# A change to a kernel

A Trainium2 kernel in raw Bass. Each change is traced through the code before it is run; then its result is given, and at the end why.

## The inputs

From the reference program:

~~~python
D_MODEL = 1024
BATCH = 1
SEQ = 512
DEPTH = 2
HEAD_DIM = 64
BLOCK = 128
A_Q_HEADS = 8
A_KV_HEADS = 2
A_WINDOW = 128
B_Q_HEADS = 8
B_KV_HEADS = 2
CMP_LEN = 32
CMP_STRIDE = 16
CMP_HIDDEN = 128
SLC_LEN = 64
N_SLC = 16
N_LOCAL_SLC = 2
B_WINDOW = 512
D_FF = 2816
CONV_WIDTH = 3
ROPE_THETA = 10000.0
EPS = 1e-6
TINY = 1e-30
A_WIDTH = A_Q_HEADS * HEAD_DIM
A_KV_WIDTH = A_KV_HEADS * HEAD_DIM
B_WIDTH = B_Q_HEADS * HEAD_DIM
B_KV_WIDTH = B_KV_HEADS * HEAD_DIM
N_NSA_GATES = 3 * B_Q_HEADS
IN_SIZES = (A_WIDTH, A_KV_WIDTH, A_KV_WIDTH,
            B_WIDTH, B_KV_WIDTH, B_KV_WIDTH, B_KV_WIDTH, B_KV_WIDTH, B_KV_WIDTH, B_KV_WIDTH,
            N_NSA_GATES, D_MODEL, D_MODEL)
IN_COLS = sum(IN_SIZES)
SSM_HEAD_DIM = 64
SSM_HEADS = D_MODEL // SSM_HEAD_DIM
SSM_WIDTH = SSM_HEADS * SSM_HEAD_DIM
SSM_GROUPS = 2
SSM_STATE = 128
SSM_CONV = 7
SSM_CHUNK = 128
ATTN_HEAD_DIM = 64
ATTN_HEADS = D_MODEL // ATTN_HEAD_DIM
ATTN_KV_HEADS = ATTN_HEADS // 4
WINDOW = 128
def setup_inputs(seed=0):
    out = dict(first_inputs(seed))
    for name, value in second_inputs(seed + 1).items():
        if name != "x":
            out[name + "_2"] = value
    return out
def setup_inputs(seed=0):
    import zlib
    import numpy as np
    out = dict(_drawn_inputs(seed))
    spreads = {}
    factors = {'cmp_b1': 3.645,
     'ffn_conv_b': 4.15,
     'conv_b_2': 8.0,
     'd_skip_2': 2.67,
     'attn_sink_2': 8.0,
     'ffn_conv_b_2': 8.0,
     'rel_bias_2': 2.743}
    for name, (base, spread) in spreads.items():
        noise = np.random.default_rng([zlib.crc32(name.encode()), seed]).standard_normal(out[name].shape)
        drawn = base * np.exp(spread * noise) if base else spread * noise
        out[name] = __import__('jax').numpy.asarray(drawn.astype(out[name].dtype))
    for name, factor in factors.items():
        out[name] = (out[name] * factor).astype(out[name].dtype)
    return out
~~~

## The kernel

This version passes the check below. Parts that the changes do not touch are left out, as marked.

~~~python
from contextlib import ExitStack
import concourse.bass as bass
import numpy as np
from concourse import mybir
F32 = mybir.dt.float32
F32R = mybir.dt.float32r
I32 = mybir.dt.int32
ALU = mybir.AluOpType
ACT = mybir.ActivationFunctionType
AX = mybir.AxisListType
P = 128
S = 512
NB = S // P
D = 1024
DT = D // P
HD = 64
# ... lines 17 to 31 left out
N_SLOTS = N_TILES + 1
# ... lines 33 to 42 left out
class Stage:
    def __init__(self, sem, name, known):
        self.sem, self.name, self.known = sem, name, known
        self.count, self.i, self.per, self.layer = 0, 0, 0, 0
    def begin(self, layer):
        self.layer, self.count = layer * self.known.get((self.name, "total"), 1), 0
    def end(self):
        self.known[self.name, "total"] = self.count
    def tick(self):
        self.count += 1
        return self.sem, 1
    def so_far(self):
# ... lines 55 to 60 stand in the diff
def rolled(eng, n, body, stages, peel=0):
    starts = [s.count for s in stages]
    for s, start in zip(stages, starts):
        s.per = s.known.get((s.name, "per", start), 1)
    for i in range(peel):
        for s, start in zip(stages, starts):
            s.count = start
            s.i = i
        body(i)
    with eng.Fori(peel, n) as i:
        for s, start in zip(stages, starts):
            s.count, s.i = start, i
        body(i)
    for s, start in zip(stages, starts):
        per = s.count - start
        s.known[s.name, "per", start] = per
# ... lines 77 to 83 stand in the diff
PAR1 = 16 * 5
SSD = [(d, c if d == 0 else NB - 1 - c, g) for d in range(2) for c in range(NB) for g in range(2)]
def first_chunk(d, c):
    return c == (0 if d == 0 else NB - 1)
def last_chunk(d, c):
    return c == (NB - 1 if d == 0 else 0)
# ... lines 90 to 95 left out
def build(nc, a, known):
    with ExitStack() as ctx:
        sems = {n: ctx.enter_context(nc.semaphore(n)) for n in STAGES}
        st = {n: Stage(s, n, known) for n, s in sems.items()}
        def norm_stages(name):
            return {k: Stage(ctx.enter_context(nc.semaphore(f"{name}_{k}")), f"{name}_{k}", known)
                    for k in ("sq", "pe", "rs", "dve", "hi")}
        norm = {n: norm_stages(n) for n in ("pre1", "post1", "fpre1", "fpost1", "pre2", "grp2", "fpre2", "last")}
        sem = {n: ctx.enter_context(nc.semaphore(n)) for n in
               ("raw0", "raw1", "w_split", "tile_used", "consts", "x_in", "par1", "par2", "v_out", "v_in", "y_out", "layer_done",
                "slot_taken", "scores_seen", "swapped")}
# ... lines 107 to 113 left out
        HH = fixed("HH", [P, DT, S], F32R)
        HL = fixed("HL", [P, DT, S], F32R)
# ... lines 116 to 133 left out
        def reg(name, kb, shape, dt=F32, base=None):
            return nc.alloc_sbuf_tensor_at(name, shape, dt, offset=(region if base is None else base) + int(kb * 1024))
# ... lines 136 to 144 left out
        G = reg("G", 36, [P, 16, S])
        W1C = reg("W1C", 36, [P, 2, 16, P])
        NP1 = reg("NP1", 68, [P, 8, S])
# ... lines 148 to 150 left out
        PTS1 = reg("PTS1", 84, [P, 2, S])
# ... lines 152 to 171 left out
        XBC = reg("XBC", 0, [P, 12, S])
        Z = reg("Z", 24, [P, DT, S])
        Q2 = reg("Q2", 40, [P, DT, S])
        K2 = reg("K2", 56, [P, 2, S])
        V2 = reg("V2", 60, [P, NB, 2 * P])
        BIAS = reg("BIAS", 64, [P, 16, 3 * P])
        NP2 = reg("NP2", 88, [P, 8, S])
# ... lines 179 to 186 stand in the diff
        A2 = reg("A2", 76, [P, 2, 8, P])
        MM = reg("MM", 84, [P, 2, 8, P])
        CE = reg("CE", 92, [P, 2, 8, P])
# ... lines 190 to 216 left out
        B = [ctx.enter_context(nc.psum_tensor(f"bank{k}", [P, S], F32)) for k in range(8)]
        def used(ph, l, n):
            return l * N_SLOTS + (ph * DEPTH * N_SLOTS + CREDIT + n + 1)
        def ready(ph, l, n):
            return l * (2 * N_SLOTS) + (ph * DEPTH * N_SLOTS + CREDIT + n + 1) * 2
        def units1():
            out = []
            for i in range(NB):
                for mm in (0, 2):
                    bs = [b for b in (i - 1, i) if b >= 0]
                    mask = BAND[:, (2 - len(bs)) * P:2 * P]
                    out.append(dict(i=i, sink=mm * 2, gate=None, first=mm == 0, last=mm == 2, dst=QA, t0=0, units=[
                        dict(q=QA, t=mm + u // 2, g=u % 2, k=K3[:, 2, :], v=V3[:, 2], vo=0, bs=bs, mask=mask,
                             cmp=None, start=True, stop=True) for u in range(4)]))
            for i in range(NB):
                for m in range(4):
                    bs = list(range(i + 1))
                    mask = CAUS[:, (NB - 1 - i) * P:S]
                    out.append(dict(i=i, sink=None, gate=m * 4, first=m == 0, last=m == 3, dst=QB, t0=0, units=[
                        dict(q=QB, t=m, g=u % 2, k=K3[:, u // 2, :], v=V3[:, u // 2], vo=0, bs=bs, mask=mask,
                             cmp=(u % 2, m) if u < 2 else None, start=u < 2, stop=u >= 2) for u in range(4)]))
            return out
        def units2():
            out = []
            for i in range(NB):
                for tp in range(4):
                    bs = [b for b in (i - 1, i, i + 1) if 0 <= b < NB]
                    j0 = (bs[0] - i + 1) * P
                    us = []
                    for u in range(4):
                        t, g = 2 * tp + u // 2, u % 2
                        kt = t // 4
                        us.append(dict(q=Q2, t=t, g=g, k=K2[:, kt, :], v=V2, vo=kt * P, bs=bs,
                                       mask=BIAS[:, t * 2 + g, j0:j0 + len(bs) * P], cmp=None, start=True, stop=True))
                    out.append(dict(i=i, sink=tp * 4, gate=None, first=tp % 2 == 0, last=tp % 2 == 1, dst=Q2,
                                    t0=4 * (tp // 2), units=us))
# ... lines 253 to 259 stand in the diff
            def scores(b, u):
                un = batches[b]["units"][u]
                i, g = batches[b]["i"], un["g"]
# ... lines 263 to 267 left out
            def turn(b, u):
                un = batches[b]["units"][u]
                pe.wait_ge(*dv.at(l, ("scaled", b, u)))
# ... lines 271 to 278 left out
            def values(b, u):
# ... lines 280 to 289 left out
                for x, kb in enumerate(un["bs"]):
                    last = nc.tensor.matmul(o, un["v"][:, kb, un["vo"] + g * HD:un["vo"] + (g + 1) * HD],
                                            PTS[:, u % 2, x * P:(x + 1) * P],
# ... lines 293 to 298 left out
            prev = None
            for b in range(len(batches)):
                for u in range(4):
# ... lines 302 to 313 stand in the diff
            def exps(b, u):
                w = len(batches[b]["units"][u]["bs"]) * P
                k = (b % 2) * 4 + u
                act.wait_ge(*dv.at(l, ("scored", b, u)))
                nc.scalar.activation(NPb[:, k, :w], NPb[:, k, :w], ACT.Exp, bias=MINS[:, k:k + 1], scale=-1.0,
                                     accum_out=SUMS[:, k:k + 1]).then_inc(*me.tick())
                me.mark(("exp", b, u))
                if u == 3 and batches[b]["sink"] is not None:
                    k = (b % 2) * 4
                    act.wait_ge(*dv.at(l, ("sink", b)))
                    nc.scalar.activation(ES[:, k:k + 4], TS[:, k:k + 4], ACT.Exp).then_inc(*me.tick())
                    me.mark(("sinkexp", b))
            def copy(b, u):
                w = len(batches[b]["units"][u]["bs"]) * P
                act.wait_ge(*pe.at(l, ("t", b, u)))
                if (b, u) > (0, 1):
                    pb, pu = (b, u - 2) if u >= 2 else (b - 1, u + 2)
                    act.wait_ge(*pe.at(l, ("v", pb, pu)))
                nc.scalar.activation(PTS[:, u % 2, :w], B[PTB][:, :w], ACT.Copy).then_inc(*me.tick())
                me.mark(("copied", b, u))
            def outputs(b):
                act.wait_ge(*pe.at(l, ("v", b, 3)))
                bt = batches[b]
                dst = bt["dst"][:, bt["t0"]:bt["t0"] + 4, bt["i"] * P:(bt["i"] + 1) * P]
                nc.scalar.activation(dst, B[OB][:, :].rearrange("p (t q) -> p t q", t=4),
                                     ACT.Copy).then_inc(*me.tick())
                me.mark(("out", b))
            for u in range(4):
                exps(0, u)
            for b in range(nb):
                for u in range(4):
                    copy(b, u)
                    if u == 0 and b and batches[b - 1]["last"]:
# ... lines 347 to 355 stand in the diff
            nb = len(batches)
            def scored(b, u):
                bt = batches[b]
# ... lines 359 to 366 left out
                nc.vector.tensor_tensor_reduce(NPb[:, k, :w], B[SB[u]][:, :w], un["mask"], -SCALE, init, ALU.add,
                                               ALU.min, MINS[:, k:k + 1]).then_inc(*me.tick())
                me.mark(("scored", b, u))
                if u == 3 and bt["sink"] is not None:
                    k = (b % 2) * 4
                    dve.wait_ge(*me.so_far())
# ... lines 373 to 377 left out
            def weights(b):
                bt, k = batches[b], (b % 2) * 4
                r = RR[:, k:k + 4]
                if bt["sink"] is not None:
                    dve.wait_ge(*ac.at(l, ("sinkexp", b)))
                    nc.vector.tensor_tensor(r, SUMS[:, k:k + 4], ES[:, k:k + 4], ALU.add).then_inc(*me.tick())
# ... lines 384 to 386 left out
                dve.wait_ge(*me.so_far())
                nc.vector.reciprocal(r, r).then_inc(*me.tick())
                if bt["gate"] is not None:
                    dve.wait_ge(*me.so_far())
                    nc.vector.tensor_tensor(r, r, GT[:, bt["i"], bt["gate"]:bt["gate"] + 4],
                                            ALU.mult).then_inc(*me.tick())
                dve.wait_ge(*me.so_far())
# ... lines 394 to 401 left out
            for b in range(nb):
# ... lines 403 to 409 left out
                if more:
                    scored(b + 1, 1)
                scaled(b, 3)
# ... lines 413 to 418 stand in the diff
            N = norm[n]
            if not part:
                N["sq"].begin(l)
                N["rs"].begin(l)
            for t, src in enumerate(tiles):
                waits(t)
                if t >= 2:
                    act.wait_ge(*N["pe"].at(l, (part, t - 2)))
                elif part:
                    act.wait_ge(*N["pe"].at(l, (part - 1, len(tiles) - 2 + t)))
                nc.scalar.activation(SQ[:, t % 2, :], src, ACT.Square).then_inc(*N["sq"].tick())
                N["sq"].mark((part, t))
            act.wait_ge(*N["pe"].at(l, (part, len(tiles) - 1)))
            if part:
                act.wait_ge(*N["dve"].at(l, ("ri", part - 1)))
            nc.scalar.activation(RS[:, :], B[NBANK][:, :], ACT.Sqrt, bias=EPSB,
                                 scale=scale).then_inc(*N["rs"].tick())
# ... lines 436 to 439 left out
        def norm_pe(pe, l, n, count, parts=1):
            N = norm[n]
            N["pe"].begin(l)
            for part in range(parts):
                for t in range(count):
                    pe.wait_ge(*N["sq"].at(l, (part, t)))
                    if part and t == 0:
                        pe.wait_ge(*N["rs"].at(l, part - 1))
                    nc.tensor.matmul(B[NBANK][:, :], MEAN, SQ[:, t % 2, :], start=t == 0,
                                     stop=t == count - 1).then_inc(*N["pe"].tick())
                    N["pe"].mark((part, t))
            N["pe"].end()
        def norm_ri(dve, l, n, part=0):
            N = norm[n]
# ... lines 454 to 457 left out
        def split_dve(dve, l, n, tiles, gains, lows, his, part=0):
            N = norm[n]
# ... lines 460 to 473 left out
        def split_act(act, l, n, his, part=0):
            N = norm[n]
# ... lines 476 to 490 left out
                sp.wait_ge(sem["w_split"], ready(ph, l, n - 2))
# ... lines 492 to 506 left out
        def _(pool):
            pool.sem_inc(sem["w_split"], 2 * CREDIT)
            def split(ph, l, n, slot, width, more=0):
                per = [N_SLOTS // 2, N_SLOTS // 2 - 1][slot]
                pool.wait_ge(sem[f"raw{slot}"], l * (16 * per) + loads(ph, per, n, slot))
                pool.wait_ge(sem["tile_used"], used(ph, l, n - 2))
                pool.sem_inc(sem["slot_taken"], 1)
                nc.gpsimd.tensor_scalar(flat(WH, slot)[:, 0:width], RAW[:, slot, 0:width], 1.0, 1.0, ALU.mult,
                                        ALU.mult).then_inc(sem["w_split"], 1)
                pool.wait_ge(sem["w_split"], ready(ph, l, n) - 1)
                nc.gpsimd.tensor_tensor(flat(WL, slot)[:, 0:width], RAW[:, slot, 0:width],
                                        flat(WH, slot)[:, 0:width].bitcast(F32),
                                        ALU.subtract).then_inc(sem["w_split"], 1 + more)
# ... lines 520 to 536 left out
        def _(pe):
            pe.sem_inc(sem["tile_used"], CREDIT)
            def product(out, slot, wk, xh, xl, ks, start, stop):
                n = len(ks)
                for j, k in enumerate(ks):
                    for p, (w, x) in enumerate(((WH, xh), (WH, xl), (WL, xh))):
                        last = nc.tensor.matmul(out, w[:, slot, wk + j, :], x[:, k, :],
                                                start=start and j == 0 and p == 0, stop=stop and j == n - 1 and p == 2)
                return last
# ... lines 546 to 551 stand in the diff
                    pe.wait_ge(*norm[N]["dve"].at(l, ("low", 0, k)))
                    last = product(B[0][:, :], 0 if N.startswith("pre") else T_UP % 2, k, xh, xl, [k], k == 0, k == 7)
                last.then_inc(sem["tile_used"], 1)
            def up(ph, l, N, ac, dv):
                def body(i):
                    for j in range(4):
                        n = i * 4 + (T_UP + j)
                        if isinstance(i, int) and j == 0:
                            first_tile(ph, l, N, HH, HL)
                            continue
                        if not isinstance(i, int):
                            pe.wait_ge(*dv.at(l, ("read", j), i - 1))
                        tile(ph, l, n, (T_UP + j) % 2, j, HH, HL)
                rolled(pe, FT // 2, body, [], peel=1)
            def down_all(ph, l, st_g, st_read):
                pe.wait_ge(*st_g.at(l, ("low", 1), FT // 2 - 1))
                n = DT // 2
                def body(i, first=False, last=False):
                    for m in range(2):
# ... lines 571 to 574 left out
                        pe.wait_ge(sem["w_split"], ready(ph, l, n0 + 1))
                        product(B[m][:, :], 1 - T_DOWN % 2, 0, GH, GL, list(range(KD, FT)), False, True)\
                            .then_inc(sem["tile_used"], 2 if last and m == 1 else 1)
# ... lines 578 to 588 left out
            with pe.Fori(0, DEPTH) as l:
                norm_pe(pe, l, "pre1", DT)
                me, ac, dv = st["in1_pe"], st["in1_act"], st["in1_dve"]
                me.begin(l)
                def post(n):
                    p = POST.index(n)
                    bank = 6 + p % 2
# ... lines 596 to 667 left out
                post(16)
                cmp_turn(3)
                me.end()
# ... lines 671 to 685 stand in the diff
                        n = i * 2 + (T_BR + j)
                        slot = (T_BR + j) % 2
                        if not isinstance(i, int):
                            pe.wait_ge(*st["br_dve"].at(l, ("read", j), i - 1))
                        pe.wait_ge(sem["w_split"], ready(0, l, n))
                        product(B[2 * j][:, :], slot, 0, HH, HL, [0, 1, 2, 3], True, True)
                        product(B[2 * j + 1][:, :], slot, 4, HH, HL, [4, 5, 6, 7], True, True)\
                            .then_inc(sem["tile_used"], 1)
                rolled(pe, 4, branches, [], peel=1)
# ... lines 695 to 707 left out
            with pe.Fori(0, DEPTH) as l:
                norm_pe(pe, l, "pre2", DT)
                me, ac, dv = st["in2_pe"], st["in2_act"], st["in2_dve"]
                me.begin(l)
                def post2(n):
                    p = POST2.index(n)
                    pe.wait_ge(*ac.at(l, ("copied", n)))
                    if p >= 2:
                        pe.wait_ge(*dv.at(l, ("read", POST2[p - 2])))
# ... lines 717 to 721 left out
                for n in range(13):
# ... lines 723 to 727 left out
                    tile(1, l, n, n % 2, n % 2, HH, HL)
# ... lines 729 to 734 left out
                def xbc(i):
                    for j in range(2):
                        if not isinstance(i, int):
# ... lines 738 to 755 stand in the diff
                    for b in range(NB):
                        last = nc.tensor.transpose(B[x % 2][:, b * P:(b + 1) * P], XBC[:, x, b * P:(b + 1) * P], ID)
                    last.then_inc(*me.tick())
                    me.mark(x)
                me.end()
                me, ac, dv = st["ssd_pe"], st["ssd_act"], st["ssd_dve"]
                me.begin(l)
                pe.wait_ge(*st["tok_act"].at(l, 9))
                def decays(x):
# ... lines 765 to 767 left out
                    pe.wait_ge(*dv.at(l, ("a2", x)))
# ... lines 769 to 832 left out
                        pe.wait_ge(sem["w_split"], ready(1, l, n + 1))
                        product(B[m][:, :], 1 - T_OUT2 % 2, 0, HH, HL, list(range(8)), False, True)\
                            .then_inc(sem["tile_used"], 1)
# ... lines 836 to 841 left out
        def _(act):
# ... lines 843 to 856 left out
            def up_act(l, ph, conv_both):
                me, dv = st[f"up{ph + 1}_act"], st[f"up{ph + 1}_dve"]
                me.begin(l)
                def body(i):
                    for q in range(2):
                        for j in (2 * q, 2 * q + 1):
                            n = i * 4 + (T_UP + j)
                            act.wait_ge(sem["tile_used"], used(ph, l, n))
# ... lines 865 to 872 left out
                            if conv_both or j % 2 == 0:
                                nc.scalar.activation(CV[:, j, :], B[j][:, :], ACT.Identity, bias=b,
                                                     scale=w).then_inc(*me.tick())
# ... lines 876 to 888 left out
            with act.Fori(0, DEPTH) as l:
# ... lines 890 to 901 left out
                me, pe, dv = st["in1_act"], st["in1_pe"], st["in1_dve"]
# ... lines 903 to 932 left out
                def cmp_copy(i):
                    act.wait_ge(*cpe.at(l, ("t", i)))
                    nc.scalar.activation(PCT[:, i, :, :].rearrange("p g q -> p (g q)"), B[4 + i % 2][:, 0:2 * P],
                                         ACT.Copy).then_inc(*cm.tick())
                    cm.mark(("pct", i))
                for n in range(17):
# ... lines 939 to 946 left out
                    act.wait_ge(sem["tile_used"], used(0, l, n))
                    src = B[n % 2][:, :]
                    if n in POST:
                        p = POST.index(n)
                        if p >= 2:
                            act.wait_ge(*pe.at(l, ("post", POST[p - 2])))
                            act.wait_ge(*dv.at(l, ("read", POST[p - 2])))
                    if 9 <= n <= 12:
                        nc.scalar.activation(QR[:, n - 9, :], src, ACT.Copy).then_inc(*me.tick())
                    elif n in (6, 7):
                        nc.scalar.activation(CB[:, n - 6, :], src, ACT.Copy).then_inc(*me.tick())
                    elif n == 8:
                        nc.scalar.activation(STG[:, p % 2, :], src, ACT.Tanh, scale=0.5).then_inc(*me.tick())
                    else:
                        nc.scalar.activation(STG[:, p % 2, :], src, ACT.Copy).then_inc(*me.tick())
                    me.mark(("copied", n))
                    if n == 7:
                        swap()
                cmp_copy(2)
                cmp_exp(3)
# ... lines 967 to 985 stand in the diff
                    me.mark(("hi", t))
                me.end()
                me, dv = st["br_act"], st["br_dve"]
                me.begin(l)
                def mixed(i):
                    for j in range(2):
                        act.wait_ge(*dv.at(l, ("sum", j), i))
                        nc.scalar.activation(MXH[:, i * 2 + j, :], U1[:, j, :], ACT.Copy,
                                             scale=0.5).then_inc(*me.tick())
                        me.mark(("hi", j))
                rolled(act, 4, mixed, [me])
# ... lines 997 to 999 left out
                def out1(i):
                    for j in range(2):
                        act.wait_ge(sem["tile_used"], used(0, l, i * 2 + (T_OUT1 + j)))
                        nc.scalar.activation(Y1[:, i * 2 + j, :], B[j][:, :], ACT.Copy).then_inc(*me.tick())
# ... lines 1004 to 1020 left out
                        act.wait_ge(sem["tile_used"], used(0, l, i * 4 + (T_DOWN + 2 * m + 1)))
# ... lines 1022 to 1029 left out
            with act.Fori(0, DEPTH) as l:
# ... lines 1031 to 1041 left out
                me, pe, dv = st["in2_act"], st["in2_pe"], st["in2_dve"]
# ... lines 1043 to 1046 left out
                for n in range(13):
                    act.wait_ge(sem["tile_used"], used(1, l, n))
# ... lines 1049 to 1053 left out
                    if n < 2:
                        nc.scalar.activation(K2[:, n, :], src, ACT.Copy).then_inc(*me.tick())
                    elif n < 4:
                        nc.scalar.activation(STG2[:, p % 2, :], src, ACT.Copy).then_inc(*me.tick())
                    elif n < 12:
                        nc.scalar.activation(Q2[:, n - 4, :], src, ACT.Copy).then_inc(*me.tick())
# ... lines 1060 to 1063 left out
                act.wait_ge(*dv.at(l, "nabs"))
                nc.scalar.activation(DTMP[:, 1, :], DTMP[:, 1, :], ACT.Exp).then_inc(*me.tick())
                me.mark("e")
# ... lines 1067 to 1103 stand in the diff
                    act.wait_ge(*pe.at(l, x))
                    dst = XT[:, :, x * P:(x + 1) * P] if x < 8 else BT[:, :, (x - 8) * P:(x - 7) * P]
                    nc.scalar.activation(dst, B[x % 2][:, :].rearrange("p (b c) -> p b c", b=NB),
                                         ACT.Copy).then_inc(*me.tick())
                    me.mark(x)
                me.end()
                me, pe, dv = st["ssd_act"], st["ssd_pe"], st["ssd_dve"]
                me.begin(l)
                for x, (d, c, g) in enumerate(SSD):
# ... lines 1113 to 1120 left out
                    if keep:
                        act.wait_ge(*pe.at(l, ("dcs", x)))
                        if x >= 2 and x - 2 in KEEPS:
                            act.wait_ge(*dv.at(l, ("dsx", x - 2)))
# ... lines 1125 to 1135 left out
                act.wait_ge(*st["ssd_dve"].at(l, ("y", 15)))
                for t in range(8):
                    nc.scalar.activation(HH[:, t, :], Q2[:, t, :], ACT.Copy).then_inc(*me.tick())
# ... lines 1139 to 1141 left out
                for part in range(2):
                    norm_act(act, l, "grp2", [XBC[:, 4 * part + t, :] for t in range(4)],
                             lambda t, part=part: act.wait_ge(*st["ysplit_dve"].at(l, ("z", 4 * part + t))),
                             scale=2.0, part=part)
# ... lines 1146 to 1161 left out
        def _(dve):
# ... lines 1163 to 1217 left out
                            dve.wait_ge(sem["tile_used"], used(ph, l, i * 4 + (T_UP + 2 * q + 1)))
# ... lines 1219 to 1230 left out
            with dve.Fori(0, DEPTH) as l:
                N = norm["pre1"]
# ... lines 1233 to 1279 left out
                def c_scaled(i):
# ... lines 1281 to 1287 left out
                    dve.wait_ge(*cm.so_far())
                    V.reciprocal(sm, sm).then_inc(*cm.tick())
                    dve.wait_ge(*cm.so_far())
                    V.tensor_tensor(sm, sm, GT[:, i, 16:24], ALU.mult).then_inc(*cm.tick())
                    dve.wait_ge(*cm.so_far())
                    V.tensor_tensor(n, n, sm.unsqueeze(2).broadcast_to([P, 8, 32]), ALU.mult).then_inc(*cm.tick())
                    cm.mark(("scaled", i))
                for n in POST:
# ... lines 1296 to 1303 left out
                    if n == 8:
                        dve.wait_ge(*pe.at(l, ("post", n)))
                        V.tensor_scalar(GT[:, :, :], ps[:, :].rearrange("p (b c) -> p b c", b=NB)[:, :, 0:32],
                                        0.5, 0.5, ALU.mult, ALU.add).then_inc(*me.tick())
# ... lines 1308 to 1312 left out
                    dve.wait_ge(*me.so_far())
# ... lines 1314 to 1316 left out
                    me.mark(("read", n))
                    dve.wait_ge(*me.so_far())
                    V.tensor_tensor(dst, T1[:, p % 2, :], T2[:, p % 2, :], ALU.add).then_inc(*me.tick())
                    if n in (12, 13, 14, 15):
                        c_scored(n - 12)
                        c_scaled(n - 12)
# ... lines 1323 to 1329 stand in the diff
                    src = QA[:, t, :] if t < 4 else QB[:, t - 4, :]
                    dve.wait_ge(*ac.at(l, ("hi", t)))
                    V.tensor_tensor(HL[:, t, :], src, HH[:, t, :].bitcast(F32), ALU.subtract).then_inc(*me.tick())
                    me.mark(("low", t))
                me.end()
# ... lines 1335 to 1341 stand in the diff
                        if not isinstance(i, int):
                            dve.wait_ge(*ac.at(l, ("hi", j), i - 1))
                            dve.wait_ge(*me.so_far())
                        m = i * 2 + j
                        V.scalar_tensor_tensor(U1[:, j, :], G[:, m, :], 1.0, B[2 * j][:, :], ALU.add,
                                               ALU.mult).then_inc(*me.tick())
                        V.scalar_tensor_tensor(U2[:, j, :], G[:, m + 8, :], 1.0, B[2 * j + 1][:, :], ALU.add,
                                               ALU.mult).then_inc(*me.tick())
                        me.mark(("read", j))
                        dve.wait_ge(*me.so_far())
                        V.tensor_tensor(U1[:, j, :], U1[:, j, :], U2[:, j, :], ALU.add).then_inc(*me.tick())
# ... lines 1353 to 1359 left out
                def add_norm(n, Yb, gains):
                    N = norm[n]["dve"]
                    N.begin(l)
                    norm_ri(dve, l, n)
                    for t in range(DT):
                        V.scalar_tensor_tensor(Yb[:, t, :], Yb[:, t, :], gains[t], RI[:, :], ALU.mult,
                                               ALU.mult).then_inc(*N.tick())
                        dve.wait_ge(*N.so_far())
                        V.tensor_tensor(X[:, t, :], X[:, t, :], Yb[:, t, :], ALU.add).then_inc(*N.tick())
# ... lines 1369 to 1380 left out
            with dve.Fori(0, DEPTH) as l:
# ... lines 1382 to 1418 left out
                s(V.tensor_tensor(ADT[:, :, :], DTK[:, :, :], AROW.unsqueeze(1).broadcast_to([P, NB, 32]), ALU.mult))
                me.end()
                me, ac = st["conv_dve"], st["conv_act"]
                me.begin(l)
                dve.wait_ge(*st["in2_dve"].so_far())
                def conv(i):
                    for j in range(2):
# ... lines 1426 to 1428 left out
                        for k in (0, 1, 2, 4, 5, 6):
                            d = 3 - k
                            lo, hi = max(d, 0), S + min(d, 0)
# ... lines 1432 to 1459 stand in the diff
                def w():
                    dve.wait_ge(*me.so_far())
                def spread(x):
# ... lines 1463 to 1507 left out
                def results(x):
# ... lines 1509 to 1513 left out
                    if d == 0:
                        for t in range(4):
                            yt = XBC[:, 4 * g + t, ts]
                            V.scalar_tensor_tensor(yt, yt, P2[:, DSK + 4 * g + t, :], B[6][:, t * P:(t + 1) * P],
                                                   ALU.mult, ALU.add).then_inc(*me.tick())
                    else:
                        yt = XBC[:, 4 * g:4 * g + 4, ts]
                        V.tensor_tensor(yt, yt, B[6][:, :].rearrange("p (t l) -> p t l", t=4),
                                        ALU.add).then_inc(*me.tick())
                    me.mark(("y", x))
                    if keep:
# ... lines 1525 to 1528 left out
                        if off:
# ... lines 1530 to 1532 left out
                            V.tensor_tensor(hst, hst, b7, ALU.add).then_inc(*me.tick())
# ... lines 1534 to 1541 left out
                    if x:
                        results(x - 1)
                results(len(SSD) - 1)
                me.end()
# ... lines 1546 to 1553 stand in the diff
                    V.tensor_tensor(HL[:, t, :], Q2[:, t, :], HH[:, t, :].bitcast(F32),
                                    ALU.subtract).then_inc(*me.tick())
                    me.mark(("low", t))
                me.end()
                norm["grp2"]["dve"].begin(l)
                for part in range(2):
                    norm_ri(dve, l, "grp2", part)
                    split_dve(dve, l, "grp2", [XBC[:, 4 * part + t, :] for t in range(4)], gain2(NS)[4 * part:],
                              [YML[:, 4 * part + t, :] for t in range(4)], [YMH[:, 4 * part + t, :] for t in range(4)],
                              part=part)
# ... lines 1564 to 1566 left out
                def out2(i):
                    for m in range(2):
                        dve.wait_ge(sem["tile_used"], used(1, l, i * 4 + (T_OUT2 + 2 * m + 1)))
                        V.tensor_tensor(X[:, i * 2 + m, :], X[:, i * 2 + m, :], B[m][:, :],
                                        ALU.add).then_inc(*me.tick())
# ... lines 1572 to 1582 left out
                def down2(i):
                    for m in range(2):
                        dve.wait_ge(sem["tile_used"], used(1, l, i * 4 + (T_DOWN + 2 * m + 1)))
                        V.tensor_tensor(X[:, i * 2 + m, :], X[:, i * 2 + m, :], B[m][:, :],
                                        ALU.add).then_inc(*me.tick())
# ... lines 1588 to 1592 left out
            N = norm["last"]["dve"]
# ... lines 1594 to 1601 left out
def constants():
# ... lines 1603 to 1624 left out
    half = HD // 2
# ... lines 1626 to 1637 left out
def tiles(w, cols):
# ... lines 1639 to 1648 left out
def lay_out(x):
# ... lines 1650 to 1653 left out
    half = lambda w: w.reshape(w.shape[0] // P, P, w.shape[1] // P, P)
# ... lines 1655 to 1658 left out
    at = np.cumsum([0, 512, 128, 128, 512, 128, 128, 128, 128, 128, 128, 24, 1024, 1024])
    qa, ka, va, qb, kcb, vcb, ksb, vsb, kwb, vwb, gn, ga, gb = (np.arange(at[k], at[k + 1]) for k in range(13))
    gate = [gn[(g * 4 + m) * 3 + 1 + kind] for m in range(4) for kind in range(2) for g in range(2)]
    gate += [gn[(g * 4 + m) * 3] for g in range(2) for m in range(4)]
    for l in range(DEPTH):
        w = x["w_in"][l]
        parts = [tiles(w, np.concatenate([ksb, kwb, ka, vsb, vwb, va, kcb, vcb])), tiles(pad_cols(w[:, gate]), None),
# ... lines 1666 to 1682 left out
        parts = [tiles(w, np.concatenate([k, v, q[pair2]])), tiles(pad_cols(w[:, dt]), None),
# ... lines 1684 to 1699 left out
    ins.update(wide0=np.stack(wide[0]), wide1=np.stack(wide[1]), deep0=np.stack(deep[0]), deep1=np.stack(deep[1]),
               p1=np.stack(p1), p2=np.stack(p2), w1c=np.stack([np.stack(w) for w in w1c]), w2c=np.stack(w2c))
    return {k: np.ascontiguousarray(v) for k, v in ins.items()}
def program(ins, new_bass):
    known = {}
# ... lines 1705 to 1710 left out
        before = dict(known)
# ... lines 1712 to 1722 left out
~~~

## The check

Each version is built for the chip and then run in the instruction-level simulator with its race detector on. The run must end, and the outputs must be finite and agree with the reference within bounds. A version can fail by a data race, a semaphore race, a deadlock, NaN or inf, wrong values, a read of memory that it has not written, or a refusal by the build. The simulator fills memory that was never written with NaN and refuses most reads of bytes that still belong to an earlier tile.

## Change 1, to the kernel above

~~~diff
--- before.py
+++ after.py
@@ -55,6 +55,9 @@
         return self.sem, self.layer + self.i * self.per + self.count
     def mark(self, key):
         self.known[self.name, key] = (self.count, self.per)
+    def each(self, key, first, per, n):
+        self.known[self.name, key] = (first, per)
+        self.count = max(self.count, first + (n - 1) * per)
     def at(self, layer, key, i=0):
         count, per = self.known.get((self.name, key), (1, 1))
         return self.sem, layer * self.known.get((self.name, "total"), 1) + i * per + count
@@ -77,7 +80,7 @@
         s.count, s.i, s.per = start + n * per, 0, 0
 STAGES = """in1_act in1_pe in1_dve cmp_dve cmp_pe cmp_act att1_pe att1_act att1_dve gate1_act osplit_act
 osplit_dve br_dve br_act out1_act up1_act up1_dve down1_act post_dve in2_act in2_pe in2_dve conv_act
-conv_dve z_act z_dve tok_pe tok_act att2_pe att2_act att2_dve ssd_pe ssd_act ssd_dve ysplit_act
+conv_dve silu_act z_act z_dve tok_pe tok_act att2_pe att2_act att2_dve ssd_pe ssd_act ssd_dve ysplit_act
 ysplit_dve out2_dve up2_act up2_dve down2_dve once_dve once_act once_pe""".split()
 POST = [0, 1, 2, 3, 4, 5] + list(range(8, 17))
 POST2 = [2, 3, 12]
@@ -179,8 +182,7 @@
         PTS2 = reg("PTS2", 104, [P, 2, S])
         STG2 = reg("STG2", 108, [P, 2, S])
         CC = reg("CC", 88, [P, 2, S])
-        CT = reg("CT", 92, [P, 2, S])
-        CH = reg("CH", 96, [P, 2, S])
+        ZT = reg("ZT", 108, [P, 2, S])
         DTMP = reg("DTMP", 100, [P, 6, P])
         XT = reg("XT", 56, [P, NB, D])
         BT = reg("BT", 72, [P, NB, 2 * P])
@@ -253,7 +255,12 @@
             return out
         SB = [2, 3, 4, 5]
         PTB, OB = 6, 7
-        def att_pe(pe, l, batches, pfx, NPb, PTS, first_wait):
+        def parts(steps, tiles):
+            n = 4 * tiles
+            at = [(s + 1) * n // steps for s in range(steps)]
+            return {s: at[s] - 1 for s in range(steps) if at[s] > (at[s - 1] if s else 0)}
+        PARTS1, PARTS2 = parts(4 * 24, 16), parts(4 * 16, 8)
+        def att_pe(pe, l, batches, pfx, NPb, PTS, first_wait, between):
             me, ac, dv = st[pfx + "_pe"], st[pfx + "_act"], st[pfx + "_dve"]
             me.begin(l)
             first_wait()
@@ -302,12 +309,13 @@
                     turn(b, u)
                     if b + 1 < len(batches):
                         scores(b + 1, u)
+                    between(b * 4 + u)
                     if prev:
                         values(*prev)
                     prev = (b, u)
             values(*prev)
             me.end()
-        def att_act(act, l, batches, pfx, NPb, PTS):
+        def att_act(act, l, batches, pfx, NPb, PTS, between):
             me, pe, dv = st[pfx + "_act"], st[pfx + "_pe"], st[pfx + "_dve"]
             me.begin(l)
             nb = len(batches)
@@ -347,9 +355,10 @@
                         outputs(b - 1)
                     if b + 1 < nb:
                         exps(b + 1, u)
+                    between(b * 4 + u)
             outputs(nb - 1)
             me.end()
-        def att_dve(dve, l, batches, pfx, NPb, nsink_off, first_wait):
+        def att_dve(dve, l, batches, pfx, NPb, first_wait, between=None):
             me, pe, ac = st[pfx + "_dve"], st[pfx + "_pe"], st[pfx + "_act"]
             me.begin(l)
             first_wait()
@@ -413,6 +422,8 @@
                 if more:
                     scored(b + 1, 2)
                     scored(b + 1, 3)
+                if between:
+                    between(b)
             me.end()
         NBANK = 2
         def norm_act(act, l, n, tiles, waits, scale=1.0, part=0):
@@ -546,6 +557,15 @@
             def tile(ph, l, n, slot, bank, xh, xl, ks=range(8), start=True, stop=True, more=0):
                 pe.wait_ge(sem["w_split"], ready(ph, l, n))
                 product(B[bank][:, :], slot, 0, xh, xl, list(ks), start, stop).then_inc(sem["tile_used"], 1 + more)
+            def quarter(ph, l, part, first, bank, dv, key):
+                n, q = first + part // 4, part % 4
+                if q == 0:
+                    pe.wait_ge(sem["w_split"], ready(ph, l, n))
+                    if part >= 8:
+                        pe.wait_ge(*dv.at(l, (key, part // 4 - 2)))
+                last = product(B[bank(n)][:, :], n % 2, 2 * q, HH, HL, [2 * q, 2 * q + 1], q == 0, q == 3)
+                if q == 3:
+                    last.then_inc(sem["tile_used"], 1)
             def first_tile(ph, l, N, xh, xl):
                 pe.wait_ge(sem["w_split"], ready(ph, l, 0 if N.startswith("pre") else T_UP))
                 for k in range(8):
@@ -671,15 +691,12 @@
                 cm.end()
                 def cmp_done():
                     pe.wait_ge(*st["cmp_act"].at(l, ("pct", NB - 1)))
-                att_pe(pe, l, units1(), "att1", NP1, PTS1, cmp_done)
+                def gates(step):
+                    if step in PARTS1:
+                        quarter(0, l, PARTS1[step], 17, lambda n: (n - 17) % 2, st["gate1_act"], "gate")
                 pe.wait_ge(*st["in1_act"].at(l, ("copied", 16)))
-                def gates(i):
-                    for j in range(2):
-                        if not isinstance(i, int):
-                            pe.wait_ge(*st["gate1_act"].at(l, ("gate", j), i - 1))
-                        tile(0, l, i * 2 + (17 + j), (17 + j) % 2, j, HH, HL)
-                rolled(pe, 8, gates, [], peel=1)
-                pe.wait_ge(*st["gate1_act"].at(l, ("gate", 1), 7))
+                att_pe(pe, l, units1(), "att1", NP1, PTS1, cmp_done, gates)
+                pe.wait_ge(*st["gate1_act"].at(l, ("gate", 15)))
                 pe.wait_ge(*st["osplit_dve"].at(l, ("low", 7)))
                 def branches(i):
                     for j in range(2):
@@ -738,18 +755,18 @@
                             pe.wait_ge(*st["conv_dve"].at(l, ("read", j), i - 1))
                         tile(1, l, i * 2 + (13 + j), (13 + j) % 2, (13 + j) % 2, HH, HL)
                 rolled(pe, 6, xbc, [], peel=1)
-                def zt(i):
+                def zt(step):
+                    if step in PARTS2:
+                        quarter(1, l, PARTS2[step], 25, lambda n: n % 2, st["z_dve"], "z")
+                def conv_read():
                     for j in range(2):
-                        if isinstance(i, int):
-                            pe.wait_ge(*st["conv_dve"].at(l, ("read", j), 5))
-                        else:
-                            pe.wait_ge(*st["z_act"].at(l, ("read", j), i - 1))
-                        tile(1, l, i * 2 + (25 + j), (25 + j) % 2, (25 + j) % 2, HH, HL)
-                rolled(pe, 4, zt, [], peel=1)
-                att_pe(pe, l, units2(), "att2", NP2, PTS2, lambda: pe.wait_ge(*st["z_dve"].at(l, ("z", 1), 3)))
+                        pe.wait_ge(*st["conv_dve"].at(l, ("read", j), 5))
+                    pe.wait_ge(*st["silu_act"].at(l, ("silu", 1), 5))
+                att_pe(pe, l, units2(), "att2", NP2, PTS2, conv_read, zt)
                 me, ac = st["tok_pe"], st["tok_act"]
                 me.begin(l)
                 pe.wait_ge(*st["att2_act"].at(l, ("out", 15)))
+                pe.wait_ge(*st["z_dve"].at(l, ("z", 7)))
                 for x in range(10):
                     if x >= 2:
                         pe.wait_ge(*ac.at(l, x - 2))
@@ -967,19 +984,21 @@
                 cmp_copy(3)
                 me.end()
                 cm.end()
-                att_act(act, l, units1(), "att1", NP1, PTS1)
-                me = st["gate1_act"]
-                me.begin(l)
-                def gates(i):
-                    for j in range(2):
-                        act.wait_ge(sem["tile_used"], used(0, l, i * 2 + (17 + j)))
-                        nc.scalar.activation(G[:, i * 2 + j, :], B[j][:, :], ACT.Tanh, scale=0.5).then_inc(*me.tick())
-                        me.mark(("gate", j))
-                rolled(act, 8, gates, [me])
-                me.end()
+                gt = st["gate1_act"]
+                gt.begin(l)
+                def gates(step):
+                    part = PARTS1.get(step, 0)
+                    if part % 4 == 3:
+                        k = part // 4
+                        act.wait_ge(sem["tile_used"], used(0, l, 17 + k))
+                        nc.scalar.activation(G[:, k, :], B[k % 2][:, :], ACT.Tanh, scale=0.5).then_inc(*gt.tick())
+                        gt.mark(("gate", k))
+                att_act(act, l, units1(), "att1", NP1, PTS1, gates)
+                gt.end()
                 me = st["osplit_act"]
                 me.begin(l)
                 act.wait_ge(sem["tile_used"], used(0, l, N_IN - 1))
+                act.wait_ge(*st["att1_act"].at(l, ("out", 23)))
                 for t in range(8):
                     src = QA[:, t, :] if t < 4 else QB[:, t - 4, :]
                     nc.scalar.activation(HH[:, t, :], src, ACT.Copy).then_inc(*me.tick())
@@ -1067,37 +1086,45 @@
                 me.end()
                 me, dv = st["conv_act"], st["conv_dve"]
                 me.begin(l)
+                sl = st["silu_act"]
+                sl.begin(l)
+                sl.each(("silu", 0), 1, 2, 6)
+                sl.each(("silu", 1), 2, 2, 6)
+                def silu(j, i):
+                    act.wait_ge(*dv.at(l, ("conv", j), i))
+                    nc.scalar.activation(XBC[:, i * 2 + j, :], CC[:, j, :], ACT.Silu).then_inc(sl.sem, 1)
                 def conv(i):
                     for j in range(2):
+                        c = i * 2 + j
                         act.wait_ge(sem["tile_used"], used(1, l, i * 2 + (13 + j)))
                         if not isinstance(i, int):
-                            act.wait_ge(*dv.at(l, ("silu", j), i - 1))
-                        c = i * 2 + j
+                            act.wait_ge(*sl.at(l, ("silu", j), i - 1))
                         nc.scalar.activation(CC[:, j, :], B[(13 + j) % 2][:, :], ACT.Identity,
                                              bias=P2[:, c + XB, :],
                                              scale=P2[:, c + (XW + 3 * 12), :]).then_inc(*me.tick())
                         me.mark(("affine", j))
-                        act.wait_ge(*dv.at(l, ("conv", j), i))
-                        nc.scalar.activation(CT[:, j, :], CC[:, j, :], ACT.Tanh, scale=0.5).then_inc(*me.tick())
-                        nc.scalar.activation(CH[:, j, :], CC[:, j, :], ACT.Copy, scale=0.5).then_inc(*me.tick())
-                        me.mark(("half", j))
+                        if j:
+                            silu(0, i)
+                        elif not isinstance(i, int):
+                            silu(1, i - 1)
                 rolled(act, 6, conv, [me], peel=1)
-                me.end()
-                me, dv = st["z_act"], st["z_dve"]
-                me.begin(l)
-                def zt(i):
-                    for j in range(2):
-                        act.wait_ge(sem["tile_used"], used(1, l, i * 2 + (25 + j)))
-                        if isinstance(i, int):
-                            act.wait_ge(*st["conv_dve"].at(l, ("silu", j), 5))
-                        else:
-                            act.wait_ge(*dv.at(l, ("z", j), i - 1))
-                        nc.scalar.activation(CT[:, j, :], B[(25 + j) % 2][:, :], ACT.Tanh, scale=0.5).then_inc(*me.tick())
-                        nc.scalar.activation(CH[:, j, :], B[(25 + j) % 2][:, :], ACT.Copy, scale=0.5).then_inc(*me.tick())
-                        me.mark(("read", j))
-                rolled(act, 4, zt, [me], peel=1)
-                me.end()
-                att_act(act, l, units2(), "att2", NP2, PTS2)
+                silu(1, 5)
+                me.end()
+                sl.end()
+                zm = st["z_act"]
+                zm.begin(l)
+                def zt(step):
+                    part = PARTS2.get(step, 0)
+                    if part % 4 == 3:
+                        k = part // 4
+                        act.wait_ge(sem["tile_used"], used(1, l, 25 + k))
+                        if k >= 2:
+                            act.wait_ge(*st["z_dve"].at(l, ("z", k - 2)))
+                        nc.scalar.activation(ZT[:, k % 2, :], B[(25 + k) % 2][:, :], ACT.Tanh,
+                                             scale=0.5).then_inc(*zm.tick())
+                        zm.mark(("tanh", k))
+                att_act(act, l, units2(), "att2", NP2, PTS2, zt)
+                zm.end()
                 me, pe = st["tok_act"], st["tok_pe"]
                 me.begin(l)
                 for x in range(10):
@@ -1323,7 +1350,7 @@
                 me.mark("end")
                 me.end()
                 cm.end()
-                att_dve(dve, l, units1(), "att1", NP1, 0, lambda: dve.wait_ge(*st["cmp_dve"].so_far()))
+                att_dve(dve, l, units1(), "att1", NP1, lambda: dve.wait_ge(*st["cmp_dve"].so_far()))
                 me, ac = st["osplit_dve"], st["osplit_act"]
                 me.begin(l)
                 for t in range(8):
@@ -1335,7 +1362,7 @@
                 me, ac = st["br_dve"], st["br_act"]
                 me.begin(l)
                 dve.wait_ge(*st["osplit_dve"].at(l, ("low", 7)))
-                dve.wait_ge(*st["gate1_act"].at(l, ("gate", 1), 7))
+                dve.wait_ge(*st["gate1_act"].at(l, ("gate", 15)))
                 def mixed(i):
                     for j in range(2):
                         dve.wait_ge(sem["tile_used"], used(0, l, i * 2 + (T_BR + j)))
@@ -1432,28 +1459,29 @@
                             V.scalar_tensor_tensor(CC[:, j, lo:hi], src[:, lo - d:hi - d],
                                                    P2[:, c + (XW + 12 * k), :], CC[:, j, lo:hi], ALU.mult,
                                                    ALU.add).then_inc(*me.tick())
-                            dve.wait_ge(*me.so_far())
+                            if k != 6:
+                                dve.wait_ge(*me.so_far())
                         me.mark(("conv", j))
                         me.mark(("read", j))
-                        dve.wait_ge(*ac.at(l, ("half", j), i))
-                        V.scalar_tensor_tensor(XBC[:, c, :], CT[:, j, :], 1.0, CH[:, j, :], ALU.add,
-                                               ALU.mult).then_inc(*me.tick())
-                        me.mark(("silu", j))
                 rolled(dve, 6, conv, [me], peel=1)
                 me.end()
-                me, ac = st["z_dve"], st["z_act"]
-                me.begin(l)
-                def zt(i):
-                    for j in range(2):
-                        dve.wait_ge(*ac.at(l, ("read", j), i))
-                        V.scalar_tensor_tensor(Z[:, i * 2 + j, :], CT[:, j, :], 1.0, CH[:, j, :], ALU.add,
-                                               ALU.mult).then_inc(*me.tick())
-                        me.mark(("z", j))
-                rolled(dve, 4, zt, [me])
-                me.end()
+                zm = st["z_dve"]
+                zm.begin(l)
+                def zt(b):
+                    for step in range(4 * b - 4, 4 * b):
+                        part = PARTS2.get(step, 0)
+                        if part % 4 == 3:
+                            k = part // 4
+                            dve.wait_ge(*st["z_act"].at(l, ("tanh", k)))
+                            V.scalar_tensor_tensor(Z[:, k, :], ZT[:, k % 2, :], 1.0, B[(25 + k) % 2][:, :], ALU.add,
+                                                   ALU.mult).then_inc(*zm.tick())
+                            zm.mark(("z", k))
                 def att_first():
+                    dve.wait_ge(*st["silu_act"].at(l, ("silu", 1), 5))
                     dve.wait_ge(sem["v_in"], l * 16 + 16)
-                att_dve(dve, l, units2(), "att2", NP2, 0, att_first)
+                att_dve(dve, l, units2(), "att2", NP2, att_first, zt)
+                zt(NB * 4)
+                zm.end()
                 me, pe, ac = st["ssd_dve"], st["ssd_pe"], st["ssd_act"]
                 me.begin(l)
                 dve.wait_ge(*st["tok_act"].at(l, 9))
@@ -1546,8 +1574,10 @@
                 me, ac = st["ysplit_dve"], st["ysplit_act"]
                 me.begin(l)
                 dve.wait_ge(*st["ssd_dve"].so_far())
+                dve.wait_ge(*st["z_dve"].so_far())
                 for t in range(8):
-                    V.tensor_tensor(XBC[:, t, :], XBC[:, t, :], Z[:, t, :], ALU.mult).then_inc(*me.tick())
+                    V.scalar_tensor_tensor(XBC[:, t, :], XBC[:, t, :], 0.5, Z[:, t, :], ALU.mult,
+                                           ALU.mult).then_inc(*me.tick())
                     me.mark(("z", t))
                 for t in range(8):
                     dve.wait_ge(*ac.at(l, ("hi", t)))
~~~

### Trace

1. Hunks in order.
   - `Stage.each` records (first, per) and raises `count`.
   - `silu_act` joins STAGES.
   - CT and CH go; `ZT` appears at 108 KB, 4 KB.
   - `parts`, PARTS1 and PARTS2 are new; the three attention functions gain `between`, and att_dve loses `nsink_off`.
   - `quarter` does a fourth of a weight tile.
   - PE gates and z move inside attention; waits move with them.
   - ACT gate tanh writes G inside att1; osplit gains a wait.
   - ACT conv uses Silu straight into XBC; z tanh writes ZT.
   - DVE conv loses its silu product, z reads PSUM, ysplit multiplies by 0.5.

2. PARTS1: 96 steps, 64 parts, at[s] = 2(s+1)//3. Step 0 gives 0, step 1 gives part 0, step 2 part 1, step 3 none, step 95 part 63. The increment is never above one, so no part is skipped. PARTS2: at[s] = (s+1)//2, so part p sits at step 2p+1, and the last, 31, at step 63. The default `get(step, 0)` gives 0, and 0 % 4 is not 3, so missing steps do nothing on ACT or DVE.

3. `quarter`: does it form a whole product? Part 0 covers k 0,1 with start, part 3 covers k 6,7 with stop. `product` reads `w[:, slot, wk + j]` with wk = 2q and `x[:, k]`, so indices match. Start falls only on q 0, j 0, p 0. Attention matmuls in between use banks 2 to 7, gates use 0 and 1, so no other `first_mm` clears this group's bits; the zero region is one bank.

4. Bank reuse, phase 1. n=17 goes to bank 0 and n=18 to bank 1. Their last in1 users are n=16 and 15, closed by `pe.wait_ge(*st["in1_act"].at(l, ("copied", 16)))`, now before att_pe. n=19 (part 8) waits on `("gate", 0)`; n=32 (part 60) waits on gate 13. ACT reads `B[k % 2]` after tile_used of 17+k. Ordered.

5. Deadlock in att1? ACT's step s waits on the tile that PE finishes in its own step s, between `scores(b+1,u)` and `values(prev)`. PE got there through `turn(b,u)`, needing DVE's scaled(b,u), which needs exps(b,*) from ACT steps 4b-4 to 4b-1, all earlier. `copy(b,u)` on ACT precedes its between and needs values two steps back, issued in PE step s-1. PE's gate wait is for a tile whose ACT step is at least two earlier. No cycle. The last gate at step 95 comes before values(23,3), and outputs(23) comes after it on ACT; consistent.

6. G occupies 36 to 68 KB and is now written while att1 runs. NP1 starts at 68 and PTS1 is 84 to 88, clear. W1C (36 to 52) is read by cmp matmuls; PE passed `cmp_done` before the first quarter. Whether some other att1 operand lies in 36 to 68 is in lines left out. This cannot be closed from print.

7. HH and HL are still read by the gates in att1. Their overwriting in osplit follows `used(0, l, N_IN - 1)`, and HL follows HH through `("hi", t)`. ACT reading its own last QA/QB output is covered by the added `("out", 23)` wait. The branch stage waits on gate 15 on both PE and DVE, so G is complete before it is read.

8. Conv on ACT, by hand. i=0: affine0, affine1, silu(0,0) gives count 1. i=1: wait 1, affine0, silu(1,0) gives 2; wait 2, affine1, silu(0,1) gives 3. After i=5: silu(0,5) gives 11, then silu(1,5) gives 12. `each` says 1+2i and 2+2i, total max(11,12) = 12. The values agree, layer 1 starting at 12. Does ACT block? silu(0,i) waits on DVE conv(0,i), which depends on affine0 of i, already issued; silu(1,i-1) on affine1 of i-1. Of ACT and DVE, PE's next xbc waits only on DVE's read. No cycle.

9. The removed waits. The DVE wait after k=6 is gone; conv's mark is the k=6 tick, which silu awaits, and the preceding k values were each waited for. CC[j] is rewritten by affine only after silu(j, i-1), which had waited on conv. DVE's affine wait is in left-out lines 1426 to 1428. The "half" wait's role passes to that chain.

10. XBC readers: PE's transposes follow conv_read's wait for silu 12; DVE's later uses follow att_first's same wait. Since the semaphore reaches 12 only after every increment, all chunks are done. NP2 (88 to 104) overlays CC; DVE writes it after that same wait. DTMP (100 to 103) was consumed in in2, before conv.

11. z banks: n=25 bank 1, n=26 bank 0. xbc's last pair, 23 and 24, was read by DVE up to `("read", j), 5`, and ACT's affines precede. n=27 (part 8, step 17) waits on z 0. DVE does z 0 in zt(2), steps 4 to 7, after batch 2. PE at step 17 has already passed turn(4,1), which needs scaled(4,1), later than zt(2) on DVE. Generally tile k finishes at step 8k+7, z k in zt(2k+2), the reuse at step 8k+17. Good also for k=5: zt(12), reuse at step 57.

12. Can DVE's zt(b) block ACT? It waits on a tanh at ACT step at most 4b-1. That step needs exps(b,3) with `("sink", b)`, from scored(b,3), done in DVE batch b-1. It also needs z k-2, from zt(2k-2). PE's step 4b-1 needs scaled(b-1,3), also past. zt(0) covers steps -4 to -1, nothing; zt(16) covers 60 to 63, giving k=7. All eight are made.

13. ZT slot k%2 is rewritten after z k-2. It shares 108 to 112 KB with STG2, whose uses lie in in2, before DVE conv, which the silus awaited; PTS2 ends at 108. The DVE product has one PSUM input and one SBUF input, within the one-PSUM-input rule in the Trainium skill's PSUM page. ACT and DVE read the bank in turn, through `("tanh", k)`, so they do not collide.

14. Values. Silu(x) equals (tanh(x/2)+1)·x/2, the old product. Z is now twice silu; ysplit's 0.5 restores it, and `z_dve.so_far()` covers all eight. XT at 56 overlays V2 and BIAS only after att2 out 15, and tok waits on z 7. HH overwriting in ysplit follows PE past every z tile. Semaphores grow by one.

15. att2's old first wait on z also covered Q2 and K2 by ACT; silu 12 comes later on ACT than those copies. Loads on the DMA queue are left out, but tile order is unchanged.

16. Weighing: no printed line shows a fault. The riskiest new access is G during att1, held by `cmp_done` and gate waits but resting on an unseen layout; the reuse of z banks is closed by `pe.wait_ge(*dv.at(l, (key, part // 4 - 2)))`. The forecast is a pass, with a race or wrong values from an alias of G as the remaining risk.

Verdict before the run: it passes the check (chance of passing: 77 in 100).

### Result

The version passed the check.

## Why change 1 passed

A near version failed with a data race:

~~~text
RaceCondition: Single-core race (core 0)
READ(QB_71) without proper synchronization with prior op WRITE(QB_71) which is Activation instruction #292, but this READ is only synchronized with Activation instructions through #290.
Prior Instruction I-9385 : ACT Activation wait:S[att1_pe]>=R[Activation_tmp_9382] out=[dt.float32@QB_71_set+384:[[2048, 128], [512, 4], [1, 128]]] in=[dt.float32@bank7_set:[[512, 128], [1, 512]], 0, 1, 0] func=ActivationFunctionType.Copy  update:S[att1_act]++1
[cut]
~~~

From that version to this one (the hunks that bear on the fault; 6 others are left out):

~~~diff
--- before.py
+++ after.py
@@ -995,4 +999,5 @@
                 me.begin(l)
                 act.wait_ge(sem["tile_used"], used(0, l, N_IN - 1))
+                act.wait_ge(*st["att1_act"].at(l, ("out", 23)))
                 for t in range(8):
                     src = QA[:, t, :] if t < 4 else QB[:, t - 4, :]
~~~

The place most exposed was the start of osplit on ACT, which copies `QB` into `HH` right after attention. In the kernel before the change, the gates ran after attention. PE's later gate tiles waited on `gate1_act`, whose activations stood behind the last attention output on ACT. `used(0, l, N_IN - 1)` therefore covered that output too.

Now PE issues the last gate quarter at step 95, before `values(23,3)`, so that same wait can be met while output 23 is still outstanding. The line that keeps it right is `act.wait_ge(*st["att1_act"].at(l, ("out", 23)))`.

The near version lacks this line. Its message names the write of `QB_71` at offset 384 from `bank7`, which updates `att1_act`. That is block i = 3, and the only batch with that block and `last` set for QB is batch 23. The read is synchronized only through #290, while the write is #292. The reader is likely the osplit copy, since the message is cut before naming it. The message says that this read lacks proper synchronization with the earlier write; that a same-engine read needs it too follows if the reader is the osplit copy. The near version differs in six other hunks too, which are not printed; the printed one is the hunk given as bearing on the fault. Whether ACT would really read stale bytes on a chip was not run.

The trace in hindsight. Step 7 decided it: it named the added `("out", 23)` wait as covering ACT's read of its own last QA/QB output, though not why the older wait had stopped covering it. Recounted: gate part 63 at step 95, silu total 12, z k in `zt(2k+2)` against reuse at step 8k+17. Step 6 rested on left-out allocations, and steps 9 and 15 leaned on left-out lines as well. The simulator pass settles step 6's doubt about a G alias for this checker.

To carry over. When work that used to follow a loop is moved inside it, check which later waits covered the loop's last write only through that work, including waits for a read on the same engine.
